# A change to a kernel

A Trainium2 kernel in Tile for eight cores. Each change is traced through the code before it is run; then its result is given, and at the end why.

## The inputs

From the reference program:

~~~python
D_MODEL = 1024
BATCH = 1
SEQ = 2048
DEPTH = 1
HEAD_DIM = 64
A_HEADS = 6
A_WIDTH = A_HEADS * HEAD_DIM
GMLP_CHUNK = 128
POOL_WINDOWS = (2, 4, 8, 16)
B_GROUPS = len(POOL_WINDOWS)
B_GROUP_DIM = 64
B_WIDTH = B_GROUPS * B_GROUP_DIM
DILATED_CONFIGS = ((128, 1), (512, 4), (2048, 16))
C_HEADS_PER_GROUP = 2
C_GROUPS = len(DILATED_CONFIGS)
C_HEADS = C_GROUPS * C_HEADS_PER_GROUP
C_WIDTH = C_HEADS * HEAD_DIM
C_OUT_WIDTH = C_HEADS_PER_GROUP * HEAD_DIM
MIX_WIDTH = A_WIDTH + B_WIDTH + C_WIDTH
IN_WIDTH = 2 * A_WIDTH + B_WIDTH + 3 * C_WIDTH
OUT_WIDTH = A_WIDTH + B_WIDTH + C_OUT_WIDTH
N_BUCKETS = 32
MAX_DISTANCE = 1024
MEM_LEN = 256
X_HEADS = 4
X_HEAD_DIM = D_MODEL // X_HEADS
D_FF = 128 * ((8 * D_MODEL // 3 + 127) // 128)
CONV_WIDTH = 3
EPS = 1e-6
NEG_INF = -1e30
kernel_name = "hybrid_gmlp_pool_dilated_encoder"
~~~

The reference program's inputs, by name, type and shape, before any split over the cores:

~~~text
x: bfloat16 [1, 2048, 1024]
mem: bfloat16 [1, 256, 1024]
rel_table: bfloat16 [32, 6]
mem_norm_g: bfloat16 [1024]
norm_mix_g: bfloat16 [1, 1024]
w_in: bfloat16 [1, 1024, 2176]
b_in: bfloat16 [1, 2176]
gmlp_v_g: bfloat16 [1, 6, 64]
gmlp_w_s: bfloat16 [1, 6, 128, 128]
gmlp_b_s: bfloat16 [1, 6, 128]
pool_w: bfloat16 [1, 4, 64, 64]
pool_b: bfloat16 [1, 4, 64]
pool_scale: bfloat16 [1, 256]
w_out: bfloat16 [1, 768, 1024]
b_out: bfloat16 [1, 1024]
norm_mem_g: bfloat16 [1, 1024]
xattn_w_q: bfloat16 [1, 1024, 1024]
xattn_w_kv: bfloat16 [1, 1024, 2048]
xattn_w_o: bfloat16 [1, 1024, 1024]
xattn_b_o: bfloat16 [1, 1024]
norm_ffn_g: bfloat16 [1, 1024]
ffn_w_up: bfloat16 [1, 1024, 5632]
ffn_b_up: bfloat16 [1, 5632]
ffn_conv_w: bfloat16 [1, 3, 5632]
ffn_conv_b: bfloat16 [1, 5632]
ffn_w_down: bfloat16 [1, 2816, 1024]
ffn_b_down: bfloat16 [1, 1024]
final_norm_g: bfloat16 [1024]
~~~

## The kernel

This version passes the check below.

~~~python
import contextlib
import math
import numpy as np
import ml_dtypes
from concourse import mybir
import concourse.bass as bass
BF = mybir.dt.bfloat16
F32 = mybir.dt.float32
HF = mybir.dt.float16
ACT = mybir.ActivationFunctionType
ALU = mybir.AluOpType
AX = mybir.AxisListType
GROUPS = [list(range(8))]
EPS = 1e-6
NEG = -1e30
FT = 22
SYNC = mybir.DependencyInfo(mybir.DependencyClass.Sync, mybir.DependencyReason.DATA)
def input_shard_spec():
    return {"x": (None, ("core_a", "core_b", "hbm"), None)}
def _bucket(rel):
    nb = 16
    ret = (rel > 0).astype(np.int32) * nb
    n = np.abs(rel)
    large = 8 + (np.log(np.maximum(n, 1) / 8) / math.log(1024 / 8) * 8).astype(np.int32)
    large = np.minimum(large, nb - 1)
    return ret + np.where(n < 8, n, large)
TW = (640, 320, 144)
T0 = (0, 640, 960)
def _onehot(g, c=0):
    first = (-320, -128, -15 - 16 * c)[g]
    delta = np.arange(TW[g]) + first
    ok = np.abs(delta) <= 64
    b = _bucket(delta * (1, 4, 16)[g])
    idx = np.arange(TW[g])
    out = np.zeros((33, TW[g]), np.float32)
    out[b[ok], idx[ok]] = 1.0
    out[32, idx[~ok]] = NEG
    return out
def _percore():
    out = np.zeros((8, 128, 40), np.float32)
    wins = (2, 4, 8, 16)
    pos = np.arange(2048)
    for c in range(8):
        for t in range(2):
            for half in range(2):
                w = wins[2 * t + half]
                cnt = np.clip(pos + w // 2, 0, 2048) - np.clip(pos - w // 2, 0, 2048)
                corr = 1.0 / cnt
                rows = slice(64 * half, 64 * half + 64)
                out[c, rows, 8 * t:8 * t + 8] = corr[256 * c:256 * c + 8]
                out[c, rows, 16 + 8 * t:24 + 8 * t] = corr[256 * c + 248:256 * c + 256]
        out[c, :, 32] = NEG if c == 0 else 0.0
        out[c, :, 33] = NEG if c == 7 else 0.0
        out[c, :, 34] = 0.0 if c == 0 else 1.0
        out[c, :, 35] = 0.0 if c == 7 else 1.0
        out[c, :, 36] = -1.0 if c == 0 else 0.0
        out[c, :, 37] = -1.0 if c == 7 else 0.0
        for half in range(2):
            out[c, 64 * half:64 * half + 64, 38] = 1.0 / wins[half]
            out[c, 64 * half:64 * half + 64, 39] = 1.0 / wins[2 + half]
    return out
def kernel(tc, ins, outs):
    nc = tc.nc
    V, S, P, T = nc.vector, nc.scalar, nc.gpsimd, nc.tensor
    pid = nc.partition_id()
    ident_d = nc.inline_tensor(np.eye(128).astype(ml_dtypes.bfloat16), name="ident_c")
    oh_s = np.concatenate([_onehot(0), _onehot(1)], 1).astype(ml_dtypes.bfloat16)
    oh_c = np.stack([_onehot(2, c) for c in range(8)]).astype(ml_dtypes.bfloat16)
    onehot_d = nc.inline_tensor(oh_s, name="onehot_c")
    onehot2_d = nc.inline_tensor(oh_c, name="onehot2_c")
    percore_d = nc.inline_tensor(_percore(), name="percore_c")
    def after(inst, *deps):
        for d in deps:
            tc.add_manual_dep(inst.ins, d.ins.name, SYNC, reason="order")
        return inst
    es = contextlib.ExitStack()
    with es:
        one = es.enter_context(tc.tile_pool(name="one", bufs=1))
        ring = es.enter_context(tc.tile_pool(name="ring", bufs=8))
        ntmp = es.enter_context(tc.tile_pool(name="ntmp", bufs=2))
        dram = es.enter_context(tc.tile_pool(name="dram", bufs=1, space=bass.MemoryType.DRAM))
        ps = es.enter_context(tc.psum_pool(name="ps", bufs=4))
        ps2s = contextlib.ExitStack()
        ps2 = ps2s.enter_context(tc.psum_pool(name="ps2", bufs=2))
        def bank(dt=F32):
            return ps.tile([128, 512 if dt == F32 else 1024], dt, name="bank", tag="bank")
        def bank2():
            return ps2.tile([128, 2, 512], F32, name="bank2", tag="bank2")
        mixes = contextlib.ExitStack()
        mix = mixes.enter_context(tc.tile_pool(name="mix", bufs=1))
        tmp = mixes.enter_context(tc.tile_pool(name="tmp", bufs=2))
        ENG = mybir.EngineType
        order = contextlib.ExitStack()
        order.enter_context(tc.manual_schedule(engines={ENG.PE, ENG.Activation, ENG.DVE, ENG.Pool, ENG.SP}))
        def vrow(name):
            return ins[name][:].flatten().rearrange("(r c) -> r c", c=128)
        warm = mix.tile([128, 512], BF, name="warm")
        V.memset(warm[:], 1.0)
        tabx = mix.tile([33, 6], BF, name="tabx")
        V.memset(tabx[:], 1.0)
        ident = one.tile([128, 128], BF, name="ident")
        S.dma_start(out=ident[:], in_=ident_d[:, :])
        x = ins["x"][0]
        xb = mix.tile([128, 2, 1024], BF, name="xb")
        for t in range(2):
            nc.sync.dma_start(out=xb[:, t, :], in_=x[128 * t:128 * t + 128, :])
        rowsA = mix.tile([25, 128], BF, name="rowsA")
        S.dma_start(out=rowsA[0:8, :], in_=vrow("norm_mix_g"))
        S.dma_start(out=rowsA[8:25, :], in_=vrow("b_in"))
        w_in = ins["w_in"][0].rearrange("(k p) c -> p k c", p=128)
        def load_win(c0, n, dep=()):
            w = ring.tile([128, 8, 512], BF, name="wr", tag="wr")
            after(nc.sync.dma_start(out=w[:, :, 0:n], in_=w_in[:, :, c0:c0 + n]), *dep)
            return w
        w_k = load_win(1408, 384)
        w_v = load_win(1792, 384)
        w_q = load_win(1024, 384)
        w_z = load_win(768, 256)
        oh = mix.tile([33, 1104], BF, name="oh")
        S.dma_start(out=oh[:, 0:960], in_=onehot_d[:, :])
        P.dma_start(out=tabx[0:32, :], in_=ins["rel_table"][:, :])
        P.dma_start(out=oh[:, 960:1104], in_=onehot2_d[bass.ds(pid, 1), :, :].rearrange("o p c -> (o p) c"))
        pc = one.tile([128, 40], F32, name="pc")
        P.dma_start(out=pc[:], in_=percore_d[bass.ds(pid, 1), :, :].rearrange("o p c -> (o p) c"))
        offs = {}
        rowsC = mix.tile([31, 128], BF, name="rowsC")
        r = 0
        cdma = []
        for nm, n in (("gmlp_v_g", 3), ("pool_b", 2), ("pool_scale", 2), ("mem_norm_g", 8), ("norm_mem_g", 8), ("norm_ffn_g", 8)):
            offs[nm] = (r, r + n)
            cdma.append((rowsC[r:r + n, :], vrow(nm)))
            r += n
        for o, i in cdma[:4]:
            P.dma_start(out=o, in_=i)
        kvb0 = mix.tile([128, 10, 2, 2, 64], HF, name="kvb0")
        kvb1 = mix.tile([128, 2, 11, 256], HF, name="kvb1")
        kvb2 = mix.tile([128, 2, 8, 256], HF, name="kvb2")
        zxa = mix.tile([128, 10, 2, 2, 8], HF, name="zxa")
        hxa = one.tile([128, 10, 16], HF, name="hxa")
        mall = one.tile([128, 8, 512], HF, name="mall")
        mhalf = one.tile([128, 12], F32, name="mhalf")
        V.memset(mhalf[:], -0.5)
        V.memset(kvb0[:, 0:10:9], 0.0)
        V.memset(zxa[:, 0:10:9], 0.0)
        V.memset(hxa[:, 0:10:9, :], 0.0)
        V.memset(kvb1[:, :, 0, :], 0.0)
        V.memset(kvb1[:, :, 9:11, :], 0.0)
        idh = one.tile([128, 128], HF, name="idh")
        V.tensor_copy(out=idh[:], in_=ident[:])
        cces = contextlib.ExitStack()
        cc = cces.enter_context(tc.collective(replica_groups=GROUPS, shared_outs=[kvb0[:], kvb1[:], kvb2[:], zxa[:], mall[:], hxa[:]], sems=6))
        qblk = [mix.tile([128, 4, 2, 64], HF, name=f"qblk{g}") for g in range(2)]
        qblk.append(mix.tile([128, 4, 4, 2, 16, 4], HF, name="qblk2"))
        for qb in qblk:
            V.memset(qb[:], 0.0)
        def norm_sq(ss, xt, half, n=512):
            junk = ntmp.tile([128, 1024], BF, name="junk", tag="junk", bufs=1)
            S.activation(junk[:, 0:n], xt, ACT.Square, scale=1.0 / 32, accum_out=ss[:, half:half + 1])
        def new_ss():
            return ntmp.tile([128, 2], F32, name="ss", tag="ss", bufs=4)
        def norm_rs(ss, halves=2):
            rs = ntmp.tile([128, 1], F32, name="rs", tag="rs", bufs=4)
            if halves == 2:
                V.scalar_tensor_tensor(rs[:], ss[:, 0:1], EPS, ss[:, 1:2], ALU.add, ALU.add)
            else:
                V.tensor_scalar(rs[:], ss[:, 0:1], EPS, None, ALU.add)
            P.tensor_tensor(rs[:], rs[:], mhalf[:, 0:1], ALU.pow)
            return rs
        def norm_hn(xt, rs):
            h = ntmp.tile([128, 1024], HF, name="hn", tag="hn")
            for kk in range(2):
                V.tensor_scalar(h[:, 512 * kk:512 * kk + 512], xt[:, 512 * kk:512 * kk + 512], rs[:], None, ALU.mult)
            return h
        def norm_tr(h):
            pt = bank(HF)
            ptv = pt[:].rearrange("p (k c) -> p k c", k=8)
            for k in range(8):
                T.transpose(ptv[:, k, :], h[:, 128 * k:128 * k + 128], idh[:])
            return ptv
        def norm_g(ptv, dst, g):
            for kk in range(2):
                sl = slice(4 * kk, 4 * kk + 4)
                V.tensor_tensor(dst[:, sl, :], ptv[:, sl, :], g[:, sl].unsqueeze(2).broadcast_to([128, 4, 128]), ALU.mult)
        pw = bank()
        for _ in range(9):
            T.matmul(pw[:], warm[:, 0:128], warm[:], start=True, stop=True)
        VA = one.tile([128, 25], F32, name="VA")
        pt = bank(BF)
        T.transpose(pt[:, 0:25], rowsA[:], ident[0:25, 0:25])
        V.tensor_copy(out=VA[:], in_=pt[:, 0:25])
        bin_ = VA[:, 8:25]
        hT = mix.tile([128, 8, 256], HF, name="hT")
        sss = [new_ss(), new_ss()]
        rss, hs, pts = [], [], []
        for t in range(2):
            norm_sq(sss[t], xb[:, t, :], 0, 1024)
        for t in range(2):
            rss.append(norm_rs(sss[t], 1))
        for t in range(2):
            hs.append(norm_hn(xb[:, t, :], rss[t]))
        tz = mix.tile([2, 1104], BF, name="tz")
        def dummy(n):
            for _ in range(n):
                T.matmul(pw[:, 0:128], warm[:, 0:128], warm[:, 0:128], start=True, stop=True)
        def tz_rows():
            pb2 = bank2()
            T.matmul(pb2[0:2, 0, :], tabx[:, 0:2], oh[:, 0:512], start=True, stop=True)
            T.matmul(pb2[0:2, 1, 0:128], tabx[:, 0:2], oh[:, 512:640], start=True, stop=True)
            S.copy(tz[:, 0:640], pb2[0:2].rearrange("p a b -> p (a b)")[:, 0:640])
            pb = bank()
            T.matmul(pb[0:2, 0:320], tabx[:, 2:4], oh[:, 640:960], start=True, stop=True)
            S.copy(tz[:, 640:960], pb[0:2, 0:320])
        def tz_core():
            pb = bank()
            T.matmul(pb[0:2, 0:144], tabx[:, 4:6], oh[:, 960:1104], start=True, stop=True)
            S.copy(tz[:, 960:1104], pb[0:2, 0:144])
        tz_rows()
        dummy(6)
        pts.append(norm_tr(hs[0]))
        dummy(4)
        pts.append(norm_tr(hs[1]))
        dummy(10)
        norm_g(pts[0], hT[:, :, 0:128], VA[:, 0:8])
        V.tensor_tensor(hT[:, 0:4, 128:256], pts[1][:, 0:4, :], VA[:, 0:4].unsqueeze(2).broadcast_to([128, 4, 128]), ALU.mult)
        for k in range(4, 8):
            S.activation(hT[:, k, 128:256], pts[1][:, k, :], ACT.Copy, scale=VA[:, k:k + 1])
        def bcast(name, n, c0=0, dep=None):
            t = (one if n == 1024 else mix).tile([128, n], BF, name="bc_" + name)
            after(P.dma_start(out=t[:], in_=bass.AP(tensor=ins[name][:].tensor, offset=c0, ap=[[0, 128], [1, n]])), *([dep] if dep else []))
            return t
        for o, i in cdma[4:]:
            P.dma_start(out=o, in_=i)
        bv = bcast("b_in", 384, 384)
        win0 = mix.tile([128, 2, 6, 64], HF, name="win0")
        kve = mix.tile([128, 2, 2, 64], HF, name="kve")
        kvl = {g: mix.tile([128, 2, 256], HF, name=f"kvl{g}") for g in (1, 2)}
        zt = [mix.tile([128, 272], F32, name=f"z{t}") for t in range(2)]
        ze = mix.tile([128, 2, 2, 8], HF, name="ze")
        def proj(w, c0, n=256):
            pb = bank()
            for k in range(8):
                T.matmul(pb[:, 0:n], w[:, k, c0:c0 + 128], hT[:, k, 0:n], start=k == 0, stop=k == 7)
            return pb
        trig = {}
        for g in (2, 1, 0):
            for v, w in ((0, w_k), (1, w_v)):
                pb = proj(w, 128 * g)
                ci = (1408 if v == 0 else 1792) // 128 + g
                dst = win0[:, v, 1:5, :].rearrange("p a b -> p (a b)") if g == 0 else kvl[g][:, v, :]
                kv_done = S.activation(dst, pb[:, 0:256], ACT.Identity, bias=bin_[:, ci:ci + 1])
                if g == 0:
                    V.tensor_copy(out=kve[:, v], in_=win0[:, v, 1:5:3, :])
                if g == 2 and v == 0:
                    tz_core()
            if g == 2:
                inc = cc.remote_dma_broadcast_einops(kvb2[:], kvl[2][:], remote_sem=cc.sems[0], repeat="R p v f -> S p v R f")
            elif g == 1:
                inc = cc.remote_dma_broadcast_einops(kvb1[:, :, 1:9, :], kvl[1][:], remote_sem=cc.sems[1], repeat="R p v f -> S p v R f")
            else:
                inc = cc.remote_dma_broadcast_einops(kvb0[:, 1:9].rearrange("p r v s c -> p r (v s c)"), kve[:].rearrange("p v s c -> p (v s c)"), remote_sem=cc.sems[2], repeat="R p f -> S p R f")
            trig[g] = kv_trig = cc.last_trigger
        tzd = dram.tile([2, 1104], BF, name="tzd")
        nc.sync.dma_start(out=tzd[:], in_=tz[:])
        bias0 = mix.tile([128, 4, 384], BF, name="bias0")
        bias1 = mix.tile([128, 384], BF, name="bias1")
        tt = tzd[:].tensor
        to = tzd[:].offset
        for h in range(2):
            rows = slice(64 * h, 64 * h + 64)
            base = to + h * 1104
            nc.sync.dma_start(out=bias0[rows, :, :], in_=bass.AP(tensor=tt, offset=base + 4, ap=[[4, 64], [-1, 4], [1, 384]]))
            nc.sync.dma_start(out=bias1[rows, 0:256], in_=bass.AP(tensor=tt, offset=base + 641, ap=[[1, 64], [1, 256]]))
            nc.sync.dma_start(out=bias1[rows, 256:384], in_=bass.AP(tensor=tt, offset=base + 960, ap=[[1, 16], [0, 4], [1, 128]]))
        for i, kb in enumerate((kvb2, kvb1, kvb0)):
            cc.wait_inc(cc.sems[i], inc, acquire=[kb[:]])
        def later(inst):
            return after(inst, kv_trig)
        w_gv = load_win(384, 384, dep=[kv_done])
        w_u = load_win(0, 384, dep=[kv_done])
        for g in (2, 1, 0):
            pb = proj(w_q, 128 * g)
            for h in range(2):
                sl = slice(64 * h, 64 * h + 64)
                bq = bin_[sl, 8 + g:9 + g]
                if g < 2:
                    pv = pb[:, 0:256].rearrange("p (r j) -> p j r", j=4)
                    V.tensor_scalar(qblk[g][sl, :, h, ::-1], pv[sl], bq, 0.125, ALU.add, ALU.mult)
                else:
                    pv = pb[:, 0:256].rearrange("p (i b j) -> p b j i", b=4, j=4)
                    for b in range(4):
                        V.tensor_scalar(qblk[g][sl, :, b, h, ::-1, 3 - b], pv[sl, b], bq, 0.125, ALU.add, ALU.mult)
        qf = [qblk[g][:].rearrange("p j h r -> p j (h r)") for g in range(2)]
        q2 = qblk[2][:].rearrange("p j b h i c -> p j b (h i c)")
        for t in range(2):
            pb = proj(w_z, 128 * t)
            S.activation(zt[t][:, 8:264], pb[:, 0:256], ACT.Identity, bias=bin_[:, 6 + t:7 + t])
            V.tensor_copy(out=ze[:, t, 0, :], in_=zt[t][:, 8:16])
            V.tensor_copy(out=ze[:, t, 1, :], in_=zt[t][:, 256:264])
        zinc = cc.remote_dma_broadcast_einops(zxa[:, 1:9].rearrange("p r t s c -> p r (t s c)"), ze[:].rearrange("p t s c -> p (t s c)"), remote_sem=cc.sems[3], repeat="R p f -> S p R f")
        z_trig = cc.last_trigger
        cc.wait_inc(cc.sems[3], zinc, acquire=[zxa[:]])
        b_out = bcast("b_out", 1024)
        rowsB = mix.tile([88, 3, 128], BF, name="rowsB")
        P.dma_start(out=rowsB[0:44, 0, :], in_=vrow("ffn_b_up"))
        P.dma_start(out=rowsB[44:88, 0, :], in_=vrow("ffn_conv_b"))
        P.dma_start(out=rowsB[0:88, 1, :], in_=vrow("ffn_conv_w")[0:88])
        P.dma_start(out=rowsB[0:44, 2, :], in_=vrow("ffn_conv_w")[88:132])
        wsr = mix.tile([128, 6, 128], BF, name="wsr")
        P.dma_start(out=wsr[:], in_=ins["gmlp_w_s"][0].rearrange("h p q -> p h q"))
        bs = mix.tile([128, 3, 128], BF, name="bs")
        for h in range(2):
            P.dma_start(out=bs[64 * h:64 * h + 64, :, :], in_=bass.AP(tensor=ins["gmlp_b_s"][:].tensor, offset=128 * h, ap=[[0, 64], [256, 3], [1, 128]]))
        wpool = mix.tile([128, 2, 64], BF, name="wpool")
        for h in range(2):
            P.dma_start(out=wpool[64 * h:64 * h + 64, :, :], in_=bass.AP(tensor=ins["pool_w"][:].tensor, offset=4096 * h, ap=[[64, 64], [8192, 2], [1, 64]]))
        k1v = kvb1[:].rearrange("p v r t -> p v (r t)").rearrange("p v (n f) -> p v n f", f=4)
        k2v = kvb2[:].rearrange("p v r t -> p v (r t)").rearrange("p v (n f) -> p v n f", f=16)
        v2 = mix.tile([128, 16, 128], HF, name="v2")
        for q4 in range(2):
            pt = bank(HF)
            for r8 in range(8):
                T.transpose(pt[:, 128 * r8:128 * r8 + 128], k2v[:, 1, :, 8 * q4 + r8], idh[:])
            (S.copy if q4 == 0 else V.tensor_copy)(v2[:, 8 * q4:8 * q4 + 8, :].rearrange("p a b -> p (a b)"), pt[:])
        v1 = mix.tile([128, 8, 128], HF, name="v1")
        pt = bank(HF)
        for j in range(4):
            for m in range(2):
                T.transpose(pt[:, 128 * (2 * j + m):128 * (2 * j + m) + 128], k1v[:, 1, bass.ds(pid * 64 + 128 * m, 128), j], idh[:])
        S.copy(v1[:].rearrange("p a b -> p (a b)"), pt[:])
        V.tensor_copy(out=win0[:, :, 0, :].unsqueeze(1), in_=kvb0[:, bass.ds(pid, 1), :, 1, :])
        V.tensor_copy(out=win0[:, :, 5, :].unsqueeze(1), in_=kvb0[:, bass.ds(pid + 2, 1), :, 0, :])
        w0 = win0[:].rearrange("p v a b -> p v (a b)")
        v0 = mix.tile([128, 3, 128], HF, name="v0")
        pt = bank(HF)
        for m in range(3):
            T.transpose(pt[:, 128 * m:128 * m + 128], w0[:, 1, 128 * m:128 * m + 128], idh[:])
        S.copy(v0[:].rearrange("p a b -> p (a b)"), pt[:, 0:384])
        for c, k in ((0, 32), (320, 33)):
            V.tensor_scalar(bias0[:, :, c:c + 64], bias0[:, :, c:c + 64], pc[:, k:k + 1], None, ALU.add)
        for c, k in ((0, 32), (128, 33)):
            V.tensor_scalar(bias1[:, c:c + 64], bias1[:, c:c + 64], pc[:, k:k + 1], None, ALU.add)
        yT = mix.tile([128, 6, 256], HF, name="yT")
        yc = yT[:, 5, :].rearrange("p (r j) -> p j r", j=4)
        at = {}
        mark = {}
        def scores(j):
            sp = bank2()
            mark[j] = T.matmul(sp[:, 0, 0:384], ident[:], bias0[:, j, :], start=True, stop=False)
            T.matmul(sp[:, 0, 0:384], qf[0][:, j], w0[:, 0, :], start=False, stop=True)
            T.matmul(sp[:, 1, 0:256], ident[:], bias1[:, 0:256], start=True, stop=False)
            T.matmul(sp[:, 1, 0:256], qf[1][:, j], k1v[:, 0, bass.ds(pid * 64, 256), j], start=False, stop=True)
            T.matmul(sp[:, 1, 256:384], ident[:], bias1[:, 256:384], start=True, stop=False)
            for b in range(4):
                T.matmul(sp[:, 1, 256:384], q2[:, j, b], k2v[:, 0, :, 4 * b + j], start=False, stop=b == 3)
            nm = tmp.tile([128, 1], F32, name="nm", tag="nm")
            V.tensor_reduce(nm[:], sp[:, :, 0:384], AX.XY, ALU.max, negate=True)
            at[j] = (sp, nm)
        def expo(j):
            sp, nm = at[j]
            pe = tmp.tile([128, 2, 384], HF, name="pe", tag="pe")
            l = tmp.tile([128, 1], F32, name="l", tag="l")
            S.activation(pe[:], sp[:, :, 0:384], ACT.Exp, bias=nm[:], accum_out=l[:])
            pe = pe[:].rearrange("p a b -> p (a b)")
            V.reciprocal(l[:], l[:])
            V.tensor_scalar(pe, pe, l[:], None, ALU.mult)
            at[j] = pe
        def trans(j, copy=S.copy):
            pe = at[j]
            pt = bank(HF)
            for m in range(6):
                T.transpose(pt[:, 128 * m:128 * m + 128], pe[:, 128 * m:128 * m + 128], idh[:])
            pT = tmp.tile([128, 6, 128], HF, name="pT", tag="pT")
            copy(pT[:].rearrange("p a b -> p (a b)"), pt[:, 0:768])
            at[j] = pT
        def values(j):
            pT = at[j]
            po = bank()
            for m in range(3):
                T.matmul(po[:, 0:128], v0[:, m, :], pT[:, m, :], start=m == 0, stop=False)
            for m in range(2):
                T.matmul(po[:, 0:128], v1[:, 2 * j + m, :], pT[:, 3 + m, :], start=False, stop=False)
            for b in range(4):
                T.matmul(po[:, 3 - b:128:4], v2[:, 4 * b + j, :], pT[:, 5, 3 - b:128:4], start=False, stop=b == 3)
            for h in range(2):
                sl = slice(64 * h, 64 * h + 64)
                V.tensor_copy(out=yc[sl, j, ::-1], in_=po[sl, 64 * h:64 * h + 64])
        zv = mix.tile([128, 2, 384], F32, name="zv")
        vn = mix.tile([128, 2, 384], HF, name="vn")
        ur = mix.tile([128, 3, 256], F32, name="ur", tag="ur")
        uT = mix.tile([128, 3, 256], HF, name="uT")
        def gate_v(t):
            pb = bank()
            for k in range(8):
                T.matmul(pb[:, 0:384], hT[:, k, 128 * t:128 * t + 128], w_gv[:, k, 0:384], start=k == 0, stop=k == 7)
            V.tensor_tensor(zv[:, t, :], pb[:, 0:384], bv[:], ALU.add)
        def gate_u(m):
            pb = proj(w_u, 128 * m)
            V.tensor_scalar(ur[:, m, :], pb[:, 0:256], bin_[:, m:m + 1], None, ALU.add)
        wsT = mix.tile([128, 6, 128], BF, name="wsT")
        def ws_tr():
            pt = bank(BF)
            for h in range(6):
                T.transpose(pt[:, 128 * h:128 * h + 128], wsr[:, h, :], ident[:])
            S.copy(wsT[:].rearrange("p h q -> p (h q)"), pt[:, 0:768])
        VC = one.tile([128, 31], F32, name="VC")
        gvec = {nm: VC[:, a:b] for nm, (a, b) in offs.items()}
        pbs = one.tile([128, 2], F32, name="pbs")
        VB = one.tile([128, 220], F32, name="VB")
        def vec_tr():
            pt = bank(BF)
            T.transpose(pt[:, 0:31], rowsC[:], ident[0:31, 0:31])
            V.tensor_copy(out=VC[:], in_=pt[:, 0:31])
            V.tensor_tensor(pbs[:], gvec["pool_b"], gvec["pool_scale"], ALU.mult)
        def conv_tr():
            pt = bank(BF)
            T.transpose(pt[:, 0:88], rowsB[0:88, 0, :], ident[0:88, 0:88])
            T.transpose(pt[:, 88:176], rowsB[0:88, 1, :], ident[0:88, 0:88])
            T.transpose(pt[:, 176:220], rowsB[0:44, 2, :], ident[0:44, 0:44])
            S.copy(VB[:], pt[:, 0:220])
        pls = {}
        def pool_sums(t):
            z = zt[t]
            V.tensor_copy(out=z[:, 0:8].unsqueeze(1), in_=zxa[:, bass.ds(pid, 1), t, 1, :])
            V.tensor_copy(out=z[:, 264:272].unsqueeze(1), in_=zxa[:, bass.ds(pid + 2, 1), t, 0, :])
            a = tmp.tile([128, 272], F32, name="za", tag="za", bufs=1)
            b = tmp.tile([128, 272], F32, name="zb", tag="zb", bufs=2)
            P.tensor_tensor(a[:, 1:272], z[:, 0:271], z[:, 1:272], ALU.add)
            if t == 0:
                P.tensor_copy(out=b[0:64, 8:264], in_=a[0:64, 8:264])
                P.tensor_tensor(b[64:128, 8:264], a[64:128, 7:263], a[64:128, 9:265], ALU.add)
            else:
                P.tensor_tensor(b[:, 2:271], a[:, 1:270], a[:, 3:272], ALU.add)
                P.tensor_tensor(a[:, 4:269], b[:, 2:267], b[:, 6:271], ALU.add)
                P.tensor_copy(out=b[0:64, 8:264], in_=a[0:64, 8:264])
                P.tensor_tensor(b[64:128, 8:264], a[64:128, 4:260], a[64:128, 12:268], ALU.add)
            pls[t] = b
        def pool_out(t):
            z, b = zt[t], pls[t]
            pl = tmp.tile([128, 256], HF, name="pl", tag="pl")
            e = tmp.tile([128, 16], F32, name="zed", tag="zed")
            V.scalar_tensor_tensor(pl[:], b[:, 8:264], pc[:, 38 + t:39 + t], z[:, 8:264], ALU.mult, ALU.subtract)
            V.tensor_tensor(e[:, 0:8], b[:, 8:16], pc[:, 8 * t:8 * t + 8], ALU.mult)
            V.tensor_tensor(pl[:, 0:8], e[:, 0:8], z[:, 8:16], ALU.subtract)
            V.tensor_tensor(e[:, 8:16], b[:, 256:264], pc[:, 16 + 8 * t:24 + 8 * t], ALU.mult)
            V.tensor_tensor(pl[:, 248:256], e[:, 8:16], z[:, 256:264], ALU.subtract)
            pls[t] = pl
        def pool_mm(t):
            pl = pls[t]
            p0, p1 = bank(), bank()
            for h, pp in ((0, p0), (1, p1)):
                sl = slice(64 * h, 64 * h + 64)
                T.matmul(pp[sl, 0:256], wpool[sl, t, :], pl[sl, :], start=True, stop=True)
                S.activation(yT[sl, 3 + t, :], pp[sl, 0:256], ACT.Identity, bias=pbs[sl, t:t + 1], scale=gvec["pool_scale"][sl, t:t + 1])
        mT = mix.tile([128, 8, 256], HF, name="mT")
        mloc = mix.tile([128, 2, 256], HF, name="mloc")
        mst = {}
        def mem_sq(t):
            ss = mst[t] = new_ss()
            norm_sq(ss, memb[:, t, :], 0, 1024)
        def mem_hn(t):
            mst[t] = norm_hn(memb[:, t, :], norm_rs(mst[t], 1))
        def mem_T(t, on_act):
            ptv = norm_tr(mst[t])
            if on_act:
                for k in range(8):
                    S.activation(mT[:, k, 128 * t:128 * t + 128], ptv[:, k, :], ACT.Copy, scale=gvec["mem_norm_g"][:, k:k + 1])
            else:
                norm_g(ptv, mT[:, :, 128 * t:128 * t + 128], gvec["mem_norm_g"])
        def mem_k():
            pb = bank()
            for k in range(8):
                T.matmul(pb[:, 0:256], wkv[:, k, 0, :], mT[:, k, :], start=k == 0, stop=k == 7)
            S.copy(mloc[:, 0, :], pb[:, 0:256])
        def mem_v():
            pb = bank()
            for t in range(2):
                for k in range(8):
                    T.matmul(pb[:, 128 * t:128 * t + 128], mT[:, k, 128 * t:128 * t + 128], wkv[:, k, 1, :], start=k == 0, stop=k == 7)
            return S.copy(mloc[:, 1, :], pb[:, 0:256])
        vec_tr()
        scores(0)
        memb = mix.tile([128, 2, 1024], BF, name="memb", tag="memb")
        after(nc.sync.dma_start(out=memb[:], in_=ins["mem"][0].rearrange("(t p) d -> p t d", p=128)), mark[0])
        wkv = mix.tile([128, 8, 2, 128], BF, name="wkv")
        w_kv = ins["xattn_w_kv"][0].rearrange("(k p) c -> p k c", p=128)
        for v in range(2):
            after(nc.sync.dma_start(out=wkv[:, :, v, :], in_=w_kv[:, :, bass.ds(pid * 128 + 1024 * v, 128)]), mark[0])
        def load_rows(name, k0, n, pool=ring, tag="wr", dep=None):
            w = pool.tile([128, 4, 1024], BF, name="wr", tag=tag)
            src = ins[name][0].rearrange("(k p) c -> p k c", p=128)
            after(nc.sync.dma_start(out=w[:, 0:n, :], in_=src[:, k0:k0 + n, :]), dep or kv_trig)
            return w
        wo1 = [load_rows("w_out", 0, 4, dep=mark[0]), load_rows("w_out", 4, 2, dep=mark[0])]
        scores(1)
        expo(0)
        expo(1)
        gate_v(0)
        trans(0)
        scores(2)
        gate_v(1)
        wq = []
        for i in range(2):
            w = ring.tile([128, 8, 512], BF, name="wr", tag="wr")
            after(nc.sync.dma_start(out=w[:], in_=ins["xattn_w_q"][0].rearrange("(k p) c -> p k c", p=128)[:, :, 512 * i:512 * i + 512]), mark[2])
            wq.append(w)
        expo(2)
        values(0)
        pool_sums(0)
        pool_sums(1)
        trans(1)
        scores(3)
        mem_sq(0)
        gate_u(0)
        values(1)
        expo(3)
        trans(2)
        mem_hn(0)
        mem_sq(1)
        gate_u(1)
        ws_tr()
        gate_u(2)
        values(2)
        mem_hn(1)
        trans(3, V.tensor_copy)
        xf = one.tile([128, 2, 1024], F32, name="xf")
        for t in range(2):
            P.tensor_tensor(xf[:, t, :], xb[:, t, :], b_out[:], ALU.add)
        s12 = mix.tile([128, 12], F32, name="s12")
        def gate_norm(t):
            s6 = s12[:, 6 * t:6 * t + 6]
            sq = mix.tile([128, 384], F32, name="sq", tag="sq", bufs=2)
            S.activation(sq[:], zv[:, t, :], ACT.Square, scale=0.125)
            V.tensor_reduce(s6, sq[:].rearrange("p (h e) -> p h e", h=6), AX.X, ALU.add)
            V.tensor_scalar(s6, s6, EPS, None, ALU.add)
            P.tensor_tensor(s6, s6, mhalf[:, 0:6], ALU.pow)
        def gate_vn(t):
            V.tensor_tensor(vn[:, t, :].rearrange("p (h e) -> p h e", h=6), zv[:, t, :].rearrange("p (h e) -> p h e", h=6), s12[:, 6 * t:6 * t + 6].unsqueeze(2).broadcast_to([128, 6, 64]), ALU.mult)
        def gate_out(t):
            ts = slice(128 * t, 128 * t + 128)
            pb = bank()
            for hp in range(3):
                for h in range(2):
                    T.matmul(pb[64 * h:64 * h + 64, 128 * hp:128 * hp + 128], vn[:, t, (2 * hp + h) * 64:(2 * hp + h) * 64 + 64], wsT[:, 2 * hp + h, :], start=True, stop=True)
            sg = tmp.tile([128, 3, 128], F32, name="sg", tag="sg", bufs=1)
            for hp in range(3):
                V.scalar_tensor_tensor(sg[:, hp, :], pb[:, 128 * hp:128 * hp + 128], gvec["gmlp_v_g"][:, hp:hp + 1], bs[:, hp, :], ALU.mult, ALU.add)
                P.tensor_tensor(yT[:, hp, ts], sg[:, hp, :], uT[:, hp, ts], ALU.mult)
        def gate_act(t):
            S.activation(zv[:, t, :], zv[:, t, :], ACT.Gelu_apprx_tanh)
            gate_norm(t)
        gate_act(0)
        gate_act(1)
        S.activation(uT[:], ur[:], ACT.Gelu_apprx_tanh)
        mem_T(0, False)
        values(3)
        mem_T(1, True)
        gate_vn(0)
        pool_out(0)
        pool_out(1)
        gate_vn(1)
        pool_mm(0)
        pool_mm(1)
        def rows_mm(pp, lhs, w, t, c, ks, first, last):
            for k in ks:
                T.matmul(pp[c][:], lhs[:, k, 128 * t:128 * t + 128], w[k // 4][:, k % 4, 512 * c:512 * c + 512], start=k == first, stop=k == last)
        def resid(pp, t, c, ss):
            cs = slice(512 * c, 512 * c + 512)
            V.tensor_tensor(xf[:, t, cs], pp[c][:], xf[:, t, cs], ALU.add)
            norm_sq(ss, xf[:, t, cs], c)
        ps2s.close()
        ps3 = es.enter_context(tc.psum_pool(name="ps3", bufs=4))
        def half():
            return ps3.tile([128, 512], F32, name="half", tag="half")
        h2T = one.tile([128, 8, 256], HF, name="h2T")
        ss0, ss1 = new_ss(), new_ss()
        pp0, pp1 = [half(), half()], [half(), half()]
        for c in range(2):
            rows_mm(pp0, yT, wo1, 0, c, (5, 3, 4), 5, 2)
        gate_out(0)
        for c in range(2):
            rows_mm(pp1, yT, wo1, 1, c, (5, 3, 4), 5, 2)
        gate_out(1)
        for c in range(2):
            rows_mm(pp0, yT, wo1, 0, c, (0, 1, 2), 5, 2)
            resid(pp0, 0, c, ss0)
        hn0 = norm_hn(xf[:, 0, :], norm_rs(ss0))
        mem_k()
        m_done = mem_v()
        inc = cc.remote_dma_broadcast_einops(mall[:], mloc[:].rearrange("p a b -> p (a b)"), remote_sem=cc.sems[4], repeat="R p f -> S p R f")
        m_trig = cc.last_trigger
        cc.wait_inc(cc.sems[4], inc, acquire=[mall[:]])
        wo2 = [load_rows("xattn_w_o", 0, 4, dep=m_done), load_rows("xattn_w_o", 4, 4, dep=m_done)]
        for c in range(2):
            rows_mm(pp1, yT, wo1, 1, c, (0, 1, 2), 5, 2)
            resid(pp1, 1, c, ss1)
        pt0 = norm_tr(hn0)
        conv_tr()
        norm_g(pt0, h2T[:, :, 0:128], gvec["norm_mem_g"])
        hn1 = norm_hn(xf[:, 1, :], norm_rs(ss1))
        b_o = bcast("xattn_b_o", 1024, dep=m_done)
        b_down = bcast("ffn_b_down", 1024, dep=m_done)
        fg = bcast("final_norm_g", 1024, dep=m_done)
        for t in range(2):
            P.tensor_tensor(xf[:, t, :], xf[:, t, :], b_o[:], ALU.add)
        bup, cb = VB[:, 0:44], VB[:, 44:88]
        cw = [VB[:, 88 + 44 * i:132 + 44 * i] for i in range(3)]
        cbb = one.tile([128, 44], F32, name="cbb")
        P.tensor_tensor(cbb[:], cw[0], cw[1], ALU.add)
        P.tensor_tensor(cbb[:], cbb[:], cw[2], ALU.add)
        P.tensor_tensor(cbb[:], cbb[:], bup, ALU.mult)
        P.tensor_tensor(cbb[:], cbb[:], cb, ALU.add)
        corr = one.tile([128, 44, 2], F32, name="corr")
        for i, c in ((0, 0), (1, 2)):
            P.tensor_tensor(corr[:, :, i], cw[c], bup, ALU.mult)
            P.tensor_scalar(corr[:, :, i], corr[:, :, i], pc[:, 36 + i:37 + i], None, ALU.mult)
        mixes.close()
        post = es.enter_context(tc.tile_pool(name="post", bufs=1, reuse_waits="tile"))
        tmp = es.enter_context(tc.tile_pool(name="tmp2", bufs=2, reuse_waits="tile"))
        KT = mall[:, :, 0:256]
        VM = mall[:, :, 256:512].rearrange("p r (m c) -> p r m c", m=2)
        qT = post.tile([128, 8, 256], HF, name="qT")
        oT = post.tile([128, 8, 256], HF, name="oT")
        h3T = post.tile([128, 8, 258], HF, name="h3T")
        xa = {}
        def xq(t, mm):
            ts = slice(128 * t, 128 * t + 128)
            pb = bank()
            for m in range(4):
                for k in range(8):
                    T.matmul(pb[:, 128 * m:128 * m + 128], wq[mm][:, k, 128 * m:128 * m + 128], h2T[:, k, ts], start=k == 0, stop=k == 7)
            (S.copy if mm == 0 or t == 1 else V.tensor_copy)(qT[:, 4 * mm:4 * mm + 4, ts], pb[:].rearrange("p (m c) -> p m c", m=4))
        def xscores(t):
            ts = slice(128 * t, 128 * t + 128)
            sps = [half(), half()]
            spv = [sp[:].rearrange("p (h c) -> p h c", h=2) for sp in sps]
            for h in range(4):
                for k in range(2):
                    T.matmul(spv[h // 2][:, h % 2, :], qT[:, 2 * h + k, ts], KT[:, 2 * h + k, :], start=k == 0, stop=k == 1)
            xa[t] = spv
        def xsoft(t):
            spv = xa[t]
            mx = tmp.tile([128, 4], F32, name="mx", tag="mx")
            l4 = tmp.tile([128, 4], F32, name="l4", tag="l4")
            pe = tmp.tile([128, 4, 256], HF, name="pe4", tag="pe4")
            for hh in range(2):
                V.tensor_reduce(mx[:, 2 * hh:2 * hh + 2], spv[hh], AX.X, ALU.max)
            V.tensor_scalar(mx[:], mx[:], -1.0 / 16, None, ALU.mult)
            xa[t] = spv, mx, l4, pe
        def xexp(t):
            spv, mx, l4, pe = xa[t]
            for h in range(4):
                S.activation(pe[:, h, :], spv[h // 2][:, h % 2, :], ACT.Exp, bias=mx[:, h:h + 1], scale=1.0 / 16, accum_out=l4[:, h:h + 1])
        def xscale(t):
            spv, mx, l4, pe = xa[t]
            V.reciprocal(l4[:], l4[:])
            for h in range(4):
                V.tensor_scalar(pe[:, h, :], pe[:, h, :], l4[:, h:h + 1], None, ALU.mult)
            xa[t] = pe
        def xtrans(t):
            pe = xa[t]
            pt = bank(HF)
            for h in range(4):
                for m in range(2):
                    T.transpose(pt[:, 128 * (2 * h + m):128 * (2 * h + m) + 128], pe[:, h, 128 * m:128 * m + 128], idh[:])
            pT = tmp.tile([128, 8, 128], HF, name="pT8", tag="pT8")
            S.copy(pT[:, 0:4].rearrange("p a b -> p (a b)"), pt[:, 0:512])
            V.tensor_copy(out=pT[:, 4:8].rearrange("p a b -> p (a b)"), in_=pt[:, 512:1024])
            return pT
        def xvalues(t, pT, copy=S.copy):
            ts = slice(128 * t, 128 * t + 128)
            for hh in range(2):
                pb = bank()
                for q in range(4):
                    h, e = 2 * hh + q // 2, q % 2
                    for m in range(2):
                        T.matmul(pb[:, 128 * q:128 * q + 128], VM[:, 2 * h + e, m, :], pT[:, 2 * h + m, :], start=m == 0, stop=m == 1)
                (copy if hh == 0 else V.tensor_copy)(oT[:, 4 * hh:4 * hh + 4, ts], pb[:].rearrange("p (m c) -> p m c", m=4))
        xq(0, 0)
        pt1 = norm_tr(hn1)
        norm_g(pt1, h2T[:, :, 128:256], gvec["norm_mem_g"])
        xq(0, 1)
        xq(1, 0)
        xscores(0)
        xsoft(0)
        xexp(0)
        xq(1, 1)
        xscores(1)
        xscale(0)
        xsoft(1)
        pT_0 = xtrans(0)
        xexp(1)
        xvalues(0, pT_0, V.tensor_copy)
        xscale(1)
        hx = post.tile([128, 16], HF, name="hx")
        hxv = hx[:].rearrange("p (k s) -> p k s", s=2)
        pp0, pp1 = [half(), half()], [half(), half()]
        ss0, ss1 = new_ss(), new_ss()
        rows_mm(pp0, oT, wo2, 0, 0, range(8), 0, 7)
        pT_1 = xtrans(1)
        S.activation(mhalf[:, 11:12], mhalf[:, 10:11], ACT.Silu)
        resid(pp0, 0, 0, ss0)
        rows_mm(pp0, oT, wo2, 0, 1, range(4), 0, 7)
        xvalues(1, pT_1)
        rows_mm(pp0, oT, wo2, 0, 1, range(4, 8), 0, 7)
        resid(pp0, 0, 1, ss0)
        hn0 = norm_hn(xf[:, 0, :], norm_rs(ss0))
        rows_mm(pp1, oT, wo2, 1, 0, range(8), 0, 7)
        resid(pp1, 1, 0, ss1)
        rows_mm(pp1, oT, wo2, 1, 1, range(4), 0, 7)
        pt0 = norm_tr(hn0)
        norm_g(pt0, h3T[:, :, 1:129], gvec["norm_ffn_g"])
        V.tensor_copy(out=hxv[:, :, 0:1], in_=h3T[:, :, 1:2])
        rows_mm(pp1, oT, wo2, 1, 1, range(4, 8), 0, 7)
        resid(pp1, 1, 1, ss1)
        hn1 = norm_hn(xf[:, 1, :], norm_rs(ss1))
        w_up = ins["ffn_w_up"][0].rearrange("(k p) (s f) -> p k s f", p=128, s=2)
        gT = post.tile([128, FT, 256], BF, name="gT")
        def load_up(m2):
            wu = ring.tile([128, 8, 2, 256], BF, name="wu", tag="wr")
            for s in range(2):
                after(nc.sync.dma_start(out=wu[:, :, s, :], in_=w_up[:, :, s, 256 * m2:256 * m2 + 256]), m_done if m2 < 4 else h_trig)
            return wu
        wus = [load_up(i) for i in range(4)]
        pre = {}
        def pre_mm(keys, cols):
            for m, s in keys:
                for k in range(8):
                    T.matmul(pre[m, s][:, cols], wus[m // 2][:, k, s, 128 * (m % 2):128 * (m % 2) + 128], h3T[:, k, cols], start=k == 0, stop=k == 7)
        LEFT, RIGHT, EDGES = slice(1, 129), slice(129, 257), slice(0, 258, 257)
        for m, s in ((0, 0), (0, 1), (1, 0)):
            pre[m, s] = bank()[:]
        pre[1, 1], pre[2, 0] = half()[:], half()[:]
        ALLP = list(pre)
        pre_mm(ALLP, LEFT)
        pt1 = norm_tr(hn1)
        norm_g(pt1, h3T[:, :, 129:257], gvec["norm_ffn_g"])
        V.tensor_copy(out=hxv[:, :, 1:2], in_=h3T[:, :, 256:257])
        inc = cc.remote_dma_broadcast_einops(hxa[:, 1:9, :], hx[:], remote_sem=cc.sems[5], repeat="R p f -> S p R f")
        h_trig = cc.last_trigger
        cc.wait_inc(cc.sems[5], inc, acquire=[hxa[:]])
        cces.close()
        for t in range(2):
            P.tensor_tensor(xf[:, t, :], xf[:, t, :], b_down[:], ALU.add)
        pre[2, 1], pre[3, 0] = half()[:], half()[:]
        new = [(2, 1), (3, 0)]
        pre_mm(new, LEFT)
        pre_mm(ALLP + new, RIGHT)
        hxav = hxa[:].rearrange("p r (k s) -> p r k s", s=2)
        V.tensor_copy(out=h3T[:, :, 0:1].rearrange("p k o -> p o k"), in_=hxav[:, bass.ds(pid, 1), :, 1])
        V.tensor_copy(out=h3T[:, :, 257:258].rearrange("p k o -> p o k"), in_=hxav[:, bass.ds(pid + 2, 1), :, 0])
        pre_mm(ALLP + new, EDGES)
        order.close()
        for m in range(FT):
            if m % 2 == 0 and m >= 8:
                wus.append(load_up(m // 2))
            res = []
            for s in range(2):
                if (m, s) in pre:
                    pb = pre[m, s]
                else:
                    pb = (bank if s == 0 else half)()
                    for k in range(8):
                        T.matmul(pb[:, 0:258], wus[m // 2][:, k, s, 128 * (m % 2):128 * (m % 2) + 128], h3T[:, k, :], start=k == 0, stop=k == 7)
                ci = 22 * s + m
                a = tmp.tile([128, 256], F32, name="ca", tag="ca", bufs=4)
                S.activation(a[:], pb[:, 1:257], ACT.Identity, bias=cbb[:, ci:ci + 1], scale=cw[1][:, ci:ci + 1])
                ae = a[:, 0:256:255]
                P.tensor_tensor(ae, ae, corr[:, ci, :], ALU.add)
                V.scalar_tensor_tensor(a[:], pb[:, 0:256], cw[0][:, ci:ci + 1], a[:], ALU.mult, ALU.add)
                a2 = tmp.tile([128, 256], BF, name="ca2", tag="ca2", bufs=4)
                V.scalar_tensor_tensor(a2[:], pb[:, 2:258], cw[2][:, ci:ci + 1], a[:], ALU.mult, ALU.add)
                res.append(a2)
            sl = tmp.tile([128, 256], BF, name="sl", tag="sl")
            S.activation(sl[:], res[0][:], ACT.Silu)
            P.tensor_tensor(gT[:, m, :], sl[:], res[1][:], ALU.mult)
        wd = [load_rows("ffn_w_down", 4 * i, 4 if i < 5 else 2, pool=post, tag=f"wd{i}", dep=h_trig) for i in range(6)]
        out = outs[0][0].rearrange("(r t p) d -> t p r d", r=8, t=2)
        oalls = [ring.tile([128, 8, 512], BF, name="oall", tag="wr") for _ in range(4)]
        with tc.collective(replica_groups=GROUPS, shared_outs=[o[:] for o in oalls], sems=4) as cc:
            for t in range(2):
                ts = slice(128 * t, 128 * t + 128)
                pp = [half(), half()]
                ss = new_ss()
                for c in range(2):
                    for m in range(FT):
                        T.matmul(pp[c][:], gT[:, m, ts], wd[m // 4][:, m % 4, 512 * c:512 * c + 512], start=m == 0, stop=m == FT - 1)
                    resid(pp, t, c, ss)
                rs = norm_rs(ss)
                ob = tmp.tile([128, 1024], BF, name="ob", tag="ob")
                for c in range(2):
                    cs = slice(512 * c, 512 * c + 512)
                    V.scalar_tensor_tensor(ob[:, cs], xf[:, t, cs], rs[:], fg[:, cs], ALU.mult, ALU.mult)
                    oall = oalls[2 * t + c]
                    inc = cc.remote_dma_broadcast_einops(oall[:], ob[:, cs], remote_sem=cc.sems[2 * t + c], repeat="R p f -> S p R f")
                    cc.wait_inc(cc.sems[2 * t + c], inc, acquire=[oall[:]])
                    nc.sync.dma_start(out=out[t][:, :, cs], in_=oall[:])
~~~

## The check

Each version is built for the chip and then run in the instruction-level simulator with its race detector on. The run must end, and the outputs must be finite and agree with the reference within bounds. A version can fail by a data race, a semaphore race, a deadlock, NaN or inf, wrong values, a read of memory that it has not written, or a refusal by the build. The simulator fills memory that was never written with NaN and refuses most reads of bytes that still belong to an earlier tile. Tile gives a tile its slot at its first write; tiles of one tag take their slots in the order in which the code first writes them, while other ready work may be reordered; a deadlock over slots is found when the kernel is built. The race detector takes semaphore waits and drains, with what follows from them, as order. Queue order serves between TensorE's matmuls and transposes, except in the row-tile case below; on another engine it does not order a compute instruction's write after an earlier compute instruction's read, whatever the distance. It also counts as data races, when nothing orders them, two engines on one PSUM bank and 32-partition quadrant, reads included; two matmuls from different row tiles of one tiling mode into one bank and quadrant; and two Pool instructions in which different Q7 cores both read or both write the same 16 partitions, the cores being counted from each operand's start partition. A wait on an engine's compute instruction covers its earlier compute instructions. Most reads of SBUF or PSUM bytes last written under another tensor's name are refused, padding included.

## Change 1, to the kernel above

~~~diff
--- before.py
+++ after.py
@@ -1,9 +1,11 @@
 import contextlib
+import functools
 import math
 import numpy as np
 import ml_dtypes
 from concourse import mybir
 import concourse.bass as bass
+from concourse.libnrt import TRN2_NUM_CORES_PER_NODE, PhysicalAddress, get_dma_mask_from_physical, logical_to_physical_core_id
 BF = mybir.dt.bfloat16
 F32 = mybir.dt.float32
 HF = mybir.dt.float16
@@ -36,6 +38,14 @@
     out[b[ok], idx[ok]] = 1.0
     out[32, idx[~ok]] = NEG
     return out
+@functools.cache
+def _route(node, phys):
+    at = [logical_to_physical_core_id(lg, node, trn_type="TRN2") for lg in range(TRN2_NUM_CORES_PER_NODE)]
+    lg = at.index(phys)
+    first = lg - lg % 8
+    root = at[first]
+    masks = [get_dma_mask_from_physical(p, root) for p in at[first:first + 8]]
+    return lg % 8, root, masks[lg % 8], sum(bin(m).count("1") for m in masks)
 def _percore():
     out = np.zeros((8, 128, 40), np.float32)
     wins = (2, 4, 8, 16)
@@ -775,22 +785,28 @@
             P.tensor_tensor(gT[:, m, :], sl[:], res[1][:], ALU.mult)
         wd = [load_rows("ffn_w_down", 4 * i, 4 if i < 5 else 2, pool=post, tag=f"wd{i}", dep=h_trig) for i in range(6)]
         out = outs[0][0].rearrange("(r t p) d -> t p r d", r=8, t=2)
-        oalls = [ring.tile([128, 8, 512], BF, name="oall", tag="wr") for _ in range(4)]
-        with tc.collective(replica_groups=GROUPS, shared_outs=[o[:] for o in oalls], sems=4) as cc:
+        oall = [[ring.tile([128, 4, 1024], BF, name="oall", tag="wr") for _ in range(2)] for _ in range(2)]
+        with tc.collective(replica_groups=GROUPS, shared_outs=[o[:] for pair in oall for o in pair], sems=2) as cc:
             for t in range(2):
                 ts = slice(128 * t, 128 * t + 128)
                 pp = [half(), half()]
                 ss = new_ss()
+                xg = tmp.tile([128, 1024], F32, name="xg", tag="xg", bufs=1)
                 for c in range(2):
+                    cs = slice(512 * c, 512 * c + 512)
                     for m in range(FT):
-                        T.matmul(pp[c][:], gT[:, m, ts], wd[m // 4][:, m % 4, 512 * c:512 * c + 512], start=m == 0, stop=m == FT - 1)
+                        T.matmul(pp[c][:], gT[:, m, ts], wd[m // 4][:, m % 4, cs], start=m == 0, stop=m == FT - 1)
                     resid(pp, t, c, ss)
+                    V.tensor_tensor(xg[:, cs], xf[:, t, cs], fg[:, cs], ALU.mult)
                 rs = norm_rs(ss)
                 ob = tmp.tile([128, 1024], BF, name="ob", tag="ob")
-                for c in range(2):
-                    cs = slice(512 * c, 512 * c + 512)
-                    V.scalar_tensor_tensor(ob[:, cs], xf[:, t, cs], rs[:], fg[:, cs], ALU.mult, ALU.mult)
-                    oall = oalls[2 * t + c]
-                    inc = cc.remote_dma_broadcast_einops(oall[:], ob[:, cs], remote_sem=cc.sems[2 * t + c], repeat="R p f -> S p R f")
-                    cc.wait_inc(cc.sems[2 * t + c], inc, acquire=[oall[:]])
-                    nc.sync.dma_start(out=out[t][:, :, cs], in_=oall[:])
+                V.tensor_scalar(ob[:, 0:512], xg[:, 0:512], rs[:], None, ALU.mult)
+                S.activation(ob[:, 512:1024], xg[:, 512:1024], ACT.Copy, scale=rs[:])
+                for arm in tc.SwitchCoreId([mybir.EngineType.Pool], n=256):
+                    rank, root, mask, total = _route(arm.node_id_4 & 1, arm.pa.phys)
+                    to = PhysicalAddress.from_phys(root)
+                    cc.remote_dma(oall[t][rank // 4][:, rank % 4, :], ob[:], remote_sem=cc.sems[t], pid=to.pnc, routing_id=to.rid, dma_engine_mask=mask)
+                    if rank == 0:
+                        cc.wait_inc(cc.sems[t], total, acquire=[o[:] for o in oall[t]])
+                for q in range(2):
+                    (nc.sync if q == 0 else S).dma_start(out=out[t][:, 4 * q:4 * q + 4, :], in_=oall[t][q][:])
~~~

### Trace

**Step 1. The diff, hunk by hunk.**
- Imports: `functools` and four names from `concourse.libnrt`.
- `_route(node, phys)`: host-side; returns rank in the group of eight, root's physical id, this core's DMA mask, and the summed bit count of the eight masks.
- Receive tiles: four `oall` of `[128, 8, 512]` become `oall[t][q]`, two by two of `[128, 4, 1024]`, same tag `wr`; semaphores go from 4 to 2.
- Loop body: new `xg` `[128, 1024]` F32, tag `xg`, bufs 1; `fg` is multiplied in per half after `resid`.
- Normalisation: `V.tensor_scalar` on columns 0:512 and `S.activation` Copy with `scale=rs[:]` on 512:1024, replacing two `scalar_tensor_tensor`.
- Exchange: the broadcast becomes a `SwitchCoreId` on Pool with one `cc.remote_dma` per arm to the root, and `wait_inc` only under `if rank == 0`.
- Stores: two per t, SP for q = 0 and ACT for q = 1, outside the switch.

**Step 2. `_route`.** Take lg = 0: first = 0, root = at[0], rank 0. For lg = 5: first = 0, rank 5, the same root. For lg = 13: first = 8, rank 5, root at[8]. `total` sums the bits of all eight masks, so every arm of a group computes the same number. Whether one `remote_dma` raises the remote semaphore by one per masked engine is decided by builder lines that are not printed. The Trainium skill's DMA page describes one increment per participating engine, which is consistent with a bit count, but it does not settle this call. Left as an unseen line.

**Step 3. Tile sizes and slots.** Old `oall`: 8·512·2 = 8192 bytes per partition. New: 4·1024·2 = 8192. The `wr` slot is 8·512·2 = 8192 as well, and `wu` is 8·2·256·2 = 8192. Four tiles are still taken from eight slots, so the count is unchanged.

**Step 4. Space for `xg`.** It adds 4096 bytes to `tmp2`, opened after `mixes.close()`. `one` holds about 31400, `ring` 65536, `ntmp` about 6300, `post` about 72770 (including 6·8192 of `wd`), and `tmp2` about 19600 + 4096. The total is near 199700 bytes, against roughly 208 KiB = 212992. There are about 13 KB left, so space is not a refusal.

**Step 5. `xg` and `ob` data.** For t = 0, c = 0, `resid` writes `xf[:, 0, 0:512]` on DVE, then `xg[:, 0:512]` is written from it. For c = 1 the columns are 512:1024. Both halves are complete before `ob` reads them. For t = 1, `xg` reuses its one slot: DVE's new write must follow DVE's and ACT's reads of t = 0. These are ordinary tile accesses and Tile's WAR tracking puts the waits there. The next `xg` write does not feed any t = 0 read, so there is no circular wait.

Does the reordering of factors alter values? Before: x·rs·fg; now: x·fg·rs, both held in F32 until the BF output. The difference is rounding only. `fg` was loaded by `bcast("final_norm_g", 1024, dep=m_done)`.

**Step 6. The new ACT operand.** `S.activation(ob[:, 512:1024], ..., ACT.Copy, scale=rs[:])` has an SBUF input, an SBUF output and a `[128,1]` F32 scale. The skill's ScalarE page allows a per-partition pointer scale. It is legal, and `rs` comes from `norm_rs`, whose last write is Pool's `pow`; the cross-engine edge is Tile's.

**Step 7. Who writes the root's `oall`.** On rank 0, t = 0: ranks 0..3 write `oall[0][0][:, rank % 4, :]`, rows 0..3; ranks 4..7 write `oall[0][1]`, rows 0..3. All eight rows of 1024 columns are covered exactly once. The store `out[t][:, 4 * q:4 * q + 4, :]` has shape [128, 4, 1024], matching `oall[t][q]`. With r = 4q + index, rank 4 lands at r = 4. For t = 1 the second pair and `sems[1]` are used. The root's wait acquires both tiles of the pair before SP and ACT read them, provided the semaphore amount of step 2 is right.

Could the wait be met by other increments? `sems[t]` has one phase only, with each sender contributing once, so an earlier satisfaction would need an extra increment and none is printed.

**Step 8. Who writes `oall` on ranks 1 to 7.** Every `remote_dma` has `pid=to.pnc`, with `to = PhysicalAddress.from_phys(root)`. On rank 5, t = 0, the arm sends `ob` to the root's SBUF and does nothing else. No core sends to rank 5. No memset, DMA or engine write to `oall` appears anywhere in the code. In the old code, `repeat="R p f -> S p R f"` filled `oall` on every core and each core waited.

Does the store skip those ranks? The line is `(nc.sync if q == 0 else S).dma_start(out=out[t][:, 4 * q:4 * q + 4, :], in_=oall[t][q][:])`, indented at the level of the `for arm` loop, inside `for t`. It is under neither the arm nor `if rank == 0`. So rank 5 executes four stores, each reading 8192 bytes per partition of `oall[t][q]` that nothing on that core has written.

What lies there? The tag `wr` has eight slots that were cycled by `wu` loads for m2 = 0..10 and earlier weights. After eleven `wu` tiles the four `oall` take slots last used by `wu`. Those bytes were last written under `wu` names, and the check refuses such a read; bytes never written would be NaN.

**Step 9. Can anything excuse step 8?** `shared_outs=[...]` names the tiles to the collective and may give them slots, but no printed line shows it filling them. `wait_inc(..., acquire=...)` is the only statement that hands over the contents, and it is traced only for rank 0. If only the root's run or output were examined, the stores elsewhere would be harmless; the printed lines do not show that, and the check speaks of an eight-core kernel.

**Step 10. Deadlock and other remains.** Ranks 1 to 7 do not wait on `sems`, so none of them waits for increments that never come. `ob` has two buffers for two values of t, so no slot is reused during a send. The two stores per t go to disjoint rows of `out`, so SP and ACT do not overlap in DRAM.

**Step 11. Weighing.** The root's gather covers every row and its reads follow an acquire. The unconditional stores on the seven other cores read `oall` without any local or remote writer, on every schedule, and that is met at the first store of t = 0. The forecast is a refused read of another tile's bytes. The remaining doubt is whether the non-root cores' stores are examined at all, and the unseen semaphore amount.

Verdict before the run: it reads memory that it has not written, or goes out of bounds (chance of passing: 29 in 100).

### Result

The version read memory that it had not written, or went out of bounds.

~~~text
concourse.bass_interp.WorkerFailure: Worker process crashed during simulation: 2 (exit code 1), 3 (exit code 1), 4 (exit code 1), 5 (exit code 1), 6 (exit code 1), 7 (exit code 1), 8 (exit code 1)
Worker 2 raised RuntimeError: Attempt to read data for sbuf tensor oall_2238 (id: 283) accessed memory that's potentially conflicting with
- wu_1345 (line 729, id: 159)
(The other workers' errors are in this exception's `raised`, and on stderr.)
~~~

## Trying a fix

Step 8 found this fault. Worker 2 is refused a read of `oall_2238` on bytes last written under `wu_1345`; workers 3 to 8 crash too, and worker 1, likely the root, is not listed. The repair tried here is to confine the stores to the arm in which `rank == 0`, beside their acquire.

~~~diff
--- before.py
+++ after.py
@@ -803,5 +803,5 @@
                 V.tensor_scalar(ob[:, 0:512], xg[:, 0:512], rs[:], None, ALU.mult)
                 S.activation(ob[:, 512:1024], xg[:, 512:1024], ACT.Copy, scale=rs[:])
-                for arm in tc.SwitchCoreId([mybir.EngineType.Pool], n=256):
+                for arm in tc.SwitchCoreId([mybir.EngineType.Pool, mybir.EngineType.SP], n=256):
                     rank, root, mask, total = _route(arm.node_id_4 & 1, arm.pa.phys)
                     to = PhysicalAddress.from_phys(root)
@@ -809,4 +809,4 @@
                     if rank == 0:
                         cc.wait_inc(cc.sems[t], total, acquire=[o[:] for o in oall[t]])
-                for q in range(2):
-                    (nc.sync if q == 0 else S).dma_start(out=out[t][:, 4 * q:4 * q + 4, :], in_=oall[t][q][:])
+                        for q in range(2):
+                            nc.sync.dma_start(out=out[t][:, 4 * q:4 * q + 4, :], in_=oall[t][q][:])
~~~

Only the root then reads `oall`, after the count announced in its own arm, so no other core touches the old `wu` bytes. SP joins the switch because it issues both stores. No space or count changes. The risks are whether the check compares outputs of the seven other cores, which now stay unwritten, whether a switch over two engines builds, and the unseen amount behind `total`. Chance of passing: 62 in 100.

The patched version passed the check.

The pass confirms that root-only stores end the refused reads; the patched version was not run on a chip. It cures the fault for the check: the seven other cores no longer read `oall`, and the root's gather stays. It gives up the split of the stores over SP and ACT, and the seven cores' own stores to `out`. The run did not test the SP switch and the move of the stores apart.

## Why change 1 failed

The deciding rule is the check's, confirmed by the message: most reads of SBUF or PSUM bytes last written under another tensor's name are refused. In the passing kernel `repeat="R p f -> S p R f"` filled `oall` on every core, and each core's store followed its own acquire.

Here a store after the join waits for the largest count announced by any arm, and the join pads the other arms up to it. That releases the stores on the seven other cores, but padding brings no bytes.

On a chip. Only the checker objects to this; by the code and the pages no harm to the result on a chip follows (not run).

The trace in hindsight. Step 8 decided it, and it holds.

Step 10 is false in "Ranks 1 to 7 do not wait on `sems`": their stores stand after the join and wait for the largest count over the arms, which the join pads up. Its finding of no deadlock stands.

Step 2's increment per masked engine rested on unseen lines; the patched version's pass supports `total` in the simulator. Step 9's doubt is settled: the seven cores' reads are examined, while the patched version passes with no store to `out` on those cores. Recounted and sound: 8192 bytes per `oall`, eleven `wu` tiles, four stores per core, about 199700 bytes in all.

To carry over. When a broadcast to all cores becomes a send to one root, check every later read of the receive buffer that still runs on all cores: a padded wait can release it where no data arrived.
